# A change to a kernel

A Trainium2 kernel in raw Bass. Each change is traced through the code before it is run; then its result is given, and at the end why.

## The inputs

From the reference program:

~~~python
D_MODEL = 1024
BATCH = 1
SEQ = 512
DEPTH = 1
HEAD_DIM = 64
A_HEADS = D_MODEL // 128
B_HEADS = D_MODEL // 256
C_HEADS = D_MODEL // 256
A_DIM = A_HEADS * HEAD_DIM
B_DIM = B_HEADS * HEAD_DIM
C_DIM = C_HEADS * HEAD_DIM
D_MIX = A_DIM + B_DIM + C_DIM
IN_SPLITS = (A_DIM, A_DIM, A_DIM, A_HEADS, 2 * B_DIM, B_DIM, B_HEADS, B_HEADS, B_DIM, C_DIM, C_DIM, C_DIM, C_DIM)
IN_WIDTH = 3 * A_DIM + A_HEADS + 4 * B_DIM + 2 * B_HEADS + 4 * C_DIM
Q_BLOCK = 128
MLSTM_CHUNK = 64
HGRN_CHUNK = 16
MLSTM_CONV = 4
FFN_CONV = 3
D_FF = ((8 * D_MODEL // 3 + 255) // 256) * 256
EPS = 1e-6
ROPE_THETA = 10000.0
NORM_EPS = 1e-6
DIFF_HEADS = 4
DIFF_HEAD_DIM = 64
DIFF_V_DIM = 2 * DIFF_HEAD_DIM
DIFF_WIDTH = DIFF_HEADS * DIFF_V_DIM
DIFF_QK_COLS = DIFF_HEADS * 2 * DIFF_HEAD_DIM
MLA_HEADS = 4
MLA_NOPE = 128
MLA_ROPE = 64
MLA_V = 128
MLA_Q_RANK = 384
MLA_KV_RANK = 256
MLA_WIDTH = MLA_HEADS * MLA_V
IN_COLS = sum(SPLIT_SIZES)
_drawn_inputs = setup_inputs
def setup_inputs(seed=0):
    out = dict(first_inputs(seed))
    for name, value in second_inputs(seed + 1).items():
        if name != "x":
            out[name + "_2"] = value
    return out
def setup_inputs(seed=0):
    import zlib
    import numpy as np
    out = dict(_drawn_inputs(seed))
    spreads = {}
    factors = {'a_q_g': 5.184,
     'a_k_g': 5.099,
     'out_g': 4.174,
     'norm_ffn_g': 4.647,
     'ffn_conv_b': 4.396,
     'norm_in_2': 3.403,
     'diff_lambda_q1_2': 43.584,
     'diff_lambda_q2_2': 8.0,
     'diff_lambda_k2_2': 8.0,
     'diff_subln_2': 22.538,
     'mla_q_norm_2': 8.0,
     'mla_kv_norm_2': 8.0,
     'diff_lambda_k1_2': 8.0}
    for name, (base, spread) in spreads.items():
        noise = np.random.default_rng([zlib.crc32(name.encode()), seed]).standard_normal(out[name].shape)
        drawn = base * np.exp(spread * noise) if base else spread * noise
        out[name] = __import__('jax').numpy.asarray(drawn.astype(out[name].dtype))
    for name, factor in factors.items():
        out[name] = (out[name] * factor).astype(out[name].dtype)
    return out
~~~

## The kernel

This version passes the check below. Parts that the changes do not touch are left out, as marked.

~~~python
from contextlib import ExitStack
import numpy as np
import concourse.bass as bass
from concourse import mybir
F32 = mybir.dt.float32
F32R = mybir.dt.float32r
BF16 = mybir.dt.bfloat16
I32 = mybir.dt.int32
ACT = mybir.ActivationFunctionType
ALU = mybir.AluOpType
AX = mybir.AxisListType
P = 128
T = 512
NB = T // P
D = 1024
KD = D // P
HD = 64
# ... lines 18 to 23 stand in the diff
HSLOT = 14
EPS = 1e-6
NEG = -1e30
# ... lines 27 to 31 left out
OFF_AQ, OFF_AK, OFF_AV, OFF_AF, OFF_BQK, OFF_BV, OFF_BI, OFF_BF, OFF_BO, OFF_CQ, OFF_CF, OFF_CI, OFF_CG, _ = (
    int(v) for v in np.cumsum([0, 512, 512, 512, 8, 512, 256, 4, 4, 256, 256, 256, 256, 256]))
OFF_DQ, OFF_DK, OFF_DV, OFF_DG, OFF_CQ2, OFF_CKV, OFF_KR, OFF_MG, OFF_GD, OFF_GM, _ = (
    int(v) for v in np.cumsum([0, 512, 512, 512, 512, 384, 256, 64, 512, 1024, 1024]))
# ... lines 36 to 38 left out
                  ("w_bconv", 16), ("g_sub", 1), ("g_aq", 1), ("g_ak", 1), ("b_gate", 1), ("w_fconv", 132),
                  ("b_fconv", 44)]:
    PCOL[_name] = (sum(n for _, n in PCOL.values()), _n)
# ... lines 42 to 48 stand in the diff
    t = np.zeros((P, NCC), np.float32)
    r, c = np.arange(P)[:, None], np.arange(P)[None, :]
    def put(name, value):
        at, n = CCOL[name]
        t[:value.shape[0], at:at + n] = value
    put("ident", np.float32(r == c))
    put("ones", np.ones((P, P), np.float32))
# ... lines 56 to 65 stand in the diff
    freq = np.float32(10000.0) ** (-half / np.float32(64))
    put("freq", np.tile(freq, 4)[:, None].astype(np.float32))
    put("sign", np.where(r % 64 < 32, np.float32(-1), np.float32(1)))
    put("halfpi", np.full((P, 1), np.pi / 2, np.float32))
    return t
def two_blocks(nc, xt_d, w_in_d, b_in_d, w_gate_d, w_out_d, w_up_d, w_down_d, pos_d, w_in2_d, lam_d, w_uq_d, w_ukv_d,
               w_pd_d, w_pm_d, w_out2_d, g_fin_d, par_d, con_d, out_d):
    ctx = ExitStack()
    with ctx:
        base = 1152
        def sb(name, shape, dt, kib):
            return nc.alloc_sbuf_tensor_at(name, shape, dt, offset=base + int(round(kib * KIB)))
        def sem(name):
            return ctx.enter_context(nc.semaphore(name))
        con_in, rest_in, gmix_in, par_in, pos_in, gfin_in = (
            sem(n) for n in ("con_in", "rest_in", "gmix_in", "par_in", "pos_in", "gfin_in"))
        x_back_in = [sem(f"x_back_in{i}") for i in range(2)]
        w_hi_done, w_lo_done = (sem(n) for n in ("w_hi_done", "w_lo_done"))
        act_step, dve_step = (sem(n) for n in ("act_step", "dve_step"))
        x_in = [sem(f"x_in{k}") for k in range(KD)]
        zeros_ready = sem("zeros_ready")
        x_sq, x_sum, x_ss, x_rs, x_hi, x_lo, x_col, z_in = (
            sem(n) for n in ("x_sq", "x_sum", "x_ss", "x_rs", "x_hi", "x_lo", "x_col", "z_in"))
        lb_d, lb_e, nbcf_ready, mask_ready = (sem(n) for n in ("lb_d", "lb_e", "nbcf_ready", "mask_ready"))
        gate_ln, gate_m, gate_rows, gate_cols, negC_ready = (
# ... lines 91 to 98 stand in the diff
        yb_var, yb_rs, yb_n = (sem(n) for n in ("yb_var", "yb_rs", "yb_n"))
        fox_s_mm, fox_m, fox_e, fox_t_mm, fox_pt, fox_v_mm, fox_o_free = (
            sem(n) for n in ("fox_s_mm", "fox_m", "fox_e", "fox_t_mm", "fox_pt", "fox_v_mm", "fox_o_free"))
        ya_sq, ya_var, ya_rs, ya_n, ya_hi, ys_hi, y_lo = (sem(n) for n in ("ya_sq", "ya_var", "ya_rs", "ya_n", "ya_hi", "ys_hi", "y_lo"))
        n_sq, n_acc, n_mm, n_rs, col_mm, n_hi, n_lo = (sem(n) for n in ("n_sq", "n_acc", "n_mm", "n_rs", "col_mm", "n_hi", "n_lo"))
        gate_on, gd_on, gm_on = (sem(n) for n in ("gate_on", "gd_on", "gm_on"))
        zp_zero, conv_g, conv_u, silu_ready, hidden, hid_hi, hid_lo = (
            sem(n) for n in ("zp_zero", "conv_g", "conv_u", "silu_ready", "hidden", "hid_hi", "hid_lo"))
        rot_ready, sin_ready, cos_ready, lam_s, lam_e, lam_done, rope_z, rope_done = (
            sem(n) for n in ("rot_ready", "sin_ready", "cos_ready", "lam_s", "lam_e", "lam_done", "rope_z", "rope_done"))
        dif_s_mm, dif_m, dif_e, dif_c, dif_t_mm, dif_pt, dif_v_mm, dif_o_free = (
            sem(n) for n in ("dif_s_mm", "dif_m", "dif_e", "dif_c", "dif_t_mm", "dif_pt", "dif_v_mm", "dif_o_free"))
        yd_sq, yd_rs, yd_n = (sem(n) for n in ("yd_sq", "yd_rs", "yd_n"))
        lat_sq, lat_rs, lat_t, lat_hi, lat_lo = (sem(n) for n in ("lat_sq", "lat_rs", "lat_t", "lat_hi", "lat_lo"))
        mla_s_mm, mla_m, mla_e, mla_t_mm, mla_pt, mla_v_mm, mla_o_free = (
            sem(n) for n in ("mla_s_mm", "mla_m", "mla_e", "mla_t_mm", "mla_pt", "mla_v_mm", "mla_o_free"))
        o_hi, o_lo = (sem(n) for n in ("o_hi", "o_lo"))
        gated_d, gated_m, merged, m_hi, m_lo = (sem(n) for n in ("gated_d", "gated_m", "merged", "m_hi", "m_lo"))
        ssf_ready, xo_g, f_var, f_rs, out_act, out_dve, out_done = (
            sem(n) for n in ("ssf_ready", "xo_g", "f_var", "f_rs", "out_act", "out_dve", "out_done"))
        raw_in = [sem(f"raw_in{i}") for i in range(2)]
        tile_done = sem("tile_done")
        ring_free = [sem(f"ring_free{i}") for i in range(2)]
        raw = [sb(f"w_raw{i}", [P, SLOT], F32, 8 * i) for i in range(2)]
        whi = [sb(f"w_hi{i}", [P, SLOT], F32R, 16 + 8 * i) for i in range(3)]
        wlo = [sb(f"w_lo{i}", [P, SLOT], F32R, 40 + 8 * i) for i in range(3)]
# ... lines 125 to 132 stand in the diff
        M = 104
        xsq = sb("xsq", [P, KD, T], F32, M)
# ... lines 135 to 144 stand in the diff
        kT = sb("kT", [P, 4, T], F32, M + 36)
        av = sb("av", [P, NB, T], F32, M + 44)
        bqk = sb("bqk", [P, 4, T + 3], F32, M + 52)
        qkB = sb("qkB", [P, 4, T], F32, M + 60.25)
        bv = sb("bv", [P, NB, BH, HD + 1], F32, M + 68.25)
        bo = sb("bo", [P, 2, T], F32, M + 72.5)
        cq = sb("cq", [P, 2, NC, LC + 1], F32, M + 76.5)
        cf = sb("cf", [P, 2, NC, LC], F32, M + 80.75)
        ck = sb("ck", [P, 2, NC, LC], F32, M + 84.75)
        ci = sb("ci", [P, NB, 256], F32, M + 88.75)
# ... lines 155 to 158 left out
        g2 = sb("g2", [96, T], F32, M + 104.75)
        g3 = sb("g3", [96, T], F32, M + 106.75)
        negC = sb("negC", [8, T], F32, M + 108.75)
# ... lines 162 to 168 stand in the diff
        onB = sb("onB", [P, NB, BH, HD], F32, M + 14)
        sqB = sb("sqB", [P, NB, BH, HD], F32, M + 18)
        Pf = [sb(f"Pf{i}", [P, T], F32, M + (52, 54, 66, 68)[i]) for i in range(4)]
        PTs = [sb(f"PTs{i}", [P, T], F32, M + 56 + 2 * i) for i in range(2)]
        on = sb("on", [P, AH, HD], F32, M + 60)
        sqA = sb("sqA", [P, AH, HD], F32, M + 62)
# ... lines 175 to 224 left out
        lamv = sb("lamv", [P, 4, HD], F32, M + 117.75)
        assert M + 118.75 <= (nc.sbuf_usable_end - base) / KIB
        ring = [ctx.enter_context(nc.psum_tensor(f"ring{i}", [P, T], F32)) for i in range(2)]
        bank = [ctx.enter_context(nc.psum_tensor(f"bank{i}", [P, T], F32)) for i in range(6)]
        def cc(name, r=slice(0, P)):
            at, n = CCOL[name]
            return con[r, at:at + n]
        def pc(name, i=0, n=1, r=slice(0, P)):
            return par[r, PCOL[name][0] + i:PCOL[name][0] + i + n]
        ident = cc("ident")
        sm_at = [0]
# ... lines 236 to 242 stand in the diff
        nbcf = sm(2)
        gq8 = sm(1)
        colB = sm(32)
# ... lines 246 to 261 left out
        def chunk(name, *areas):
            parts, at = [], 0
# ... lines 264 to 275 left out
        def tile(name, of=None):
# ... lines 277 to 291 left out
        def stage(*s):
            order.append(s)
# ... lines 294 to 306 left out
        for kind, at in (("a_q", OFF_AQ), ("a_k", OFF_AK), ("a_v", OFF_AV)):
            for i in range(2):
                in_chunk(f"{kind}{i}", at + 256 * i)
        def in_tile(kind, i, of):
            if (kind, i) in tile_at:
                last_use[chunk_of[of]] = tile_at[kind, i]
            else:
                tile((kind, i), of)
            stage(kind, i)
        begun = {}
        def begin(kind, i, until):
            if (kind, i) not in begun:
                tile((kind, i))
            stage("begin", kind, i, begun.get((kind, i), 0), until)
# ... lines 321 to 328 stand in the diff
            first_half(kind, i, of)
            for s in between:
                stage(*s)
            in_tile(kind, i, of)
            for s in after:
# ... lines 334 to 377 left out
        for kind, i, of in (("c_i", 0, "c_i"), ("c_i", 1, "c_i"), ("b_qk", 0, "b_qk0"), ("b_qk", 1, "b_qk0"),
                            ("b_qk", 2, "b_qk1"), ("b_qk", 3, "b_qk1"), ("c_g", 0, "c_g"), ("c_g", 1, "c_g")):
            first_half(kind, i, of)
            stage("hg_win", next(windows))
            if (kind, i) < ("c_g", 0) or kind == "c_i" or (kind, i) == ("c_g", 0):
                products(1)
            in_tile(kind, i, of)
            stage("hg_win", next(windows))
            if kind != "c_g":
                products(1)
            if (kind, i) == ("b_qk", 3):
# ... lines 389 to 436 stand in the diff
        stage("qk_sq", 0)
        def norm(i):
            stage("qk_norm", i)
            if i + 1 < 8:
                stage("qk_sq", i + 1)
        for h, (kind, i, of) in enumerate([("a_q", 3, "a_q1")] + [("a_k", i, f"a_k{i // 2}") for i in range(4)]):
            first_half(kind, i, of)
            if h < BH:
                stage("ml_m", h)
            in_tile(kind, i, of)
# ... lines 447 to 548 left out
        for kind, at in (("dq", OFF_DQ), ("dk", OFF_DK)):
# ... lines 550 to 554 left out
        for kind, at in (("dv", OFF_DV), ("dg", OFF_DG)):
# ... lines 556 to 596 left out
        def rest_of(kind, i):
            of = {"kr": "cq1", "qn": "uqn", "qr": "uqr", "kn": "ukv", "mv": "ukv"}.get(kind, f"{kind}{i // 2}")
# ... lines 599 to 668 left out
        for c, (name, parts, n) in enumerate(chunks):
# ... lines 670 to 680 left out
        def bank_free(name):
            return ring_free[tile_at[name] % 2]
        def drains(name):
            return tile_at[name] // 2 + 1
# ... lines 685 to 687 left out
        def v3(ap, b):
            return ap.rearrange("p (a b) -> p a b", b=b)
# ... lines 690 to 697 left out
            return bank[(0, 1, 3)[(2 * u + m) % 3]]
        def mla_bank(u):
# ... lines 700 to 706 stand in the diff
            x_k = xt_d.rearrange("(k p) t -> p k t", p=P)
            def weights_in(c):
                name, parts, n = chunks[c]
                for at, nk, w, sources in parts:
                    dst = raw[c % 2][:, at:at + nk * w].rearrange("p (k n) -> p k n", k=nk)
                    col = 0
                    for src in sources:
                        sp.dma_start(dst[:, :, col:col + src.shape[2]], src).then_inc(raw_in[c % 2], 16)
                        col += src.shape[2]
            sp.dma_start(xin[:, 0, :], x_k[:, 0, :]).then_inc(x_in[0], 16)
            sp.dma_start(par[:, 0:KD], par_d[:, 0:KD]).then_inc(gmix_in, 16)
# ... lines 718 to 722 left out
            sp.dma_start(con[:, 0:2 * P + 1], con_d[:, 0:2 * P + 1]).then_inc(con_in, 16)
            sp.dma_start(par[:, KD:], par_d[:, KD:]).then_inc(par_in, 16)
            for c, (name, parts, n) in enumerate(chunks):
# ... lines 726 to 728 left out
                if c == 2:
                    sp.dma_start(con[:, 2 * P + 1:], con_d[:, 2 * P + 1:]).then_inc(rest_in, 16)
                    for i, (at, w) in enumerate(((OFF_AV, 512), (OFF_BV, 256), (OFF_CI, 256))):
                        to = (0, 512, 768)[i]
                        sp.dma_start(bias_t[:, to:to + w], b_in_d[at:at + w].partition_broadcast(P)).then_inc(rest_in, 16)
# ... lines 734 to 748 left out
        def _(pe):
# ... lines 750 to 795 left out
            for s in order:
# ... lines 797 to 799 left out
                elif kind == "x_rs":
                    pe.wait_ge(con_in, 16)
                    pe.wait_ge(x_sum, KD - 1)
                    pe.matmul(bank[4][:], cc("ones"), xsq[:, 0, :], start=True, stop=True).then_inc(x_ss, 1)
# ... lines 804 to 813 left out
                elif kind == "gate_cols":
                    pe.wait_ge(gate_rows, 2)
                    pe.wait_ge(hg_dm, 4)
                    for n, src in enumerate((g1, g3)):
                        for b in range(NB):
                            mm = pe.transpose(bank[3][:, 16 * n + 4 * b:16 * n + 4 * b + 4], src[32:36, b * P:b * P + P],
                                              con[32:36, 32:36])
                    mm.then_inc(gate_cols, 1)
                elif kind == "hg_win":
                    j = s[1]
                    n = LC - 1 - j
                    pe.wait_ge(hg_a, n + 1)
                    first = 0 if n == 0 else j
                    row = CCOL["win"][0] + LC - 1 - j
                    for p in range(2):
                        mm = pe.matmul(v3(bank[0][64 * p:64 * p + 64, :], LC)[:, :, first:], con[:, row:row + 64],
                                       v3(Ab[n % 4][:, p, :], LC)[:, :, first:], start=(n == 0), stop=(n == LC - 1))
# ... lines 831 to 886 stand in the diff
                elif kind == "ml_m":
                    h = s[1]
                    if h == 0:
                        pe.wait_ge(hg_done, 2)
# ... lines 891 to 893 left out
                    pe.matmul(bank[0][:], con[32:36, 32 + h:33 + h].broadcast_to([4, P]), g2[32:36, :],
                              start=True, stop=True).then_inc(ml_m_mm, 1)
                elif kind == "ml_s":
                    h = s[1]
# ... lines 898 to 904 stand in the diff
                    for b in range(NB):
                        pe.matmul(score(b), qkB[r, 2 + h // 2, b * P:b * P + P], qkB[r, h // 2, b * P:T],
# ... lines 907 to 955 left out
                elif kind == "fox_v":
# ... lines 957 to 961 left out
                    if qb % 2 == 0 and h % 4 == 0:
                        of = ("a_v", 2 * (h // 4) + qb // 2)
# ... lines 964 to 978 left out
                elif kind == "begin" and s[1] in ("a_v", "b_v", "c_i"):
                    of = f"a_v{s[2] // 2}" if s[1] == "a_v" else s[1]
# ... lines 981 to 1002 left out
                elif kind == "begin":
# ... lines 1004 to 1008 left out
                    col = P * (j % 4)
# ... lines 1010 to 1084 left out
                elif kind == "mv":
# ... lines 1086 to 1088 left out
                    of = [w.rearrange("p k (h n) -> p k h n", h=4) for w in (wh, wl)]
# ... lines 1090 to 1176 left out
                elif kind == "out":
# ... lines 1178 to 1182 left out
                    for e in range(2):
                        b = 2 * i + e
                        t = slice(b * P, b * P + P)
                        to = out[:, 256 * e:256 * e + 256]
                        product(to, [((mH[:, k, t], mL[:, k, t]), (wh[:, k, :], wl[:, k, :])) for k in range(KD)], last=False,
                                before=first if (c, i, e) == (0, 0, 0) else None)
# ... lines 1189 to 1192 left out
        def _(act):
            steps = [0]
            def step():
                steps[0] += 1
                return steps[0]
# ... lines 1198 to 1205 left out
            def A(out, src, func, **more):
                table(func)
                return act.activation(out, src, func, **more)
            for s in order:
# ... lines 1210 to 1242 left out
                elif kind == "c_g":
                    act.wait_ge(bank_free(s), drains(s))
                    A(cg[:, s[1], :], cg[:, s[1], :], ACT.Silu, bias=pc("b_cg", s[1])).then_inc(z_in, 1)
                elif kind == "b_o":
                    act.wait_ge(bank_free(s), drains(s))
                    A(bo[:, s[1], :], bo[:, s[1], :], ACT.Sigmoid, bias=pc("b_bo", s[1])).then_inc(z_in, 1)
                elif kind == "gates":
                    act.wait_ge(bank_free(s), drains(s))
                    A(gz[:], gz[:], ACT.Identity, bias=pc("b_gate", r=slice(0, 96))).then_inc(z_in, 1)
# ... lines 1252 to 1261 left out
                elif kind in ("b_qk", "a_q", "a_k"):
                    i = s[1]
                    dst, b = {"b_qk": (bqk[:, i, 3:T + 3], "b_bqk"), "a_q": (qT[:, i, :], "b_aq"), "a_k": (kT[:, i, :], "b_ak")}[kind]
                    act.wait_ge(bank_free(s), drains(s))
                    A(dst, dst, ACT.Identity, bias=pc(b, i)).then_inc(z_in, 1)
                elif kind == "hg_att_out":
                    act.wait_ge(hg_a_used, LC)
                    act.wait_ge(hg_q, 1)
                    A(attS[:], bank[0][:], ACT.Identity).then_inc(hg_att_s, 1)
                elif kind == "hg_kdT":
                    p = s[1]
# ... lines 1273 to 1282 stand in the diff
                    if n >= 2:
                        act.wait_ge(nrm_done, n - 1)
                    if kind == "hg_sq":
                        act.wait_ge(hg_o_mm, i + 1)
                        for hh in range(2):
                            r = slice(64 * hh, 64 * hh + 64)
                            ins = A(scr[n % 2][r, :], bank[hh][r, :], ACT.Square)
                        ins.then_inc(nrm_sq, 1)
                    else:
                        src = (qT if i < 4 else kT)[:, i % 4, :]
                        of = ("a_q" if i < 4 else "a_k", i % 4)
                        act.wait_ge(z_in, z_at[of])
                        A(scr[n % 2][:], src, ACT.Square).then_inc(nrm_sq, 1)
                elif kind in ("hg_y", "qk_norm"):
                    n = s[1] + (2 if kind == "qk_norm" else 0)
                    act.wait_ge(nrm_mm, n + 1)
                    A(scr[n % 2][:], nrm_bank(n)[:], ACT.Ln, bias=cc("eps"), scale=1.0 / HD).then_inc(act_step, 1)
# ... lines 1300 to 1347 left out
                elif kind == "n_sq":
# ... lines 1349 to 1351 left out
                    before = (KD - 1) * i + max(j - 2, 0)
# ... lines 1353 to 1384 left out
                elif kind in ("dq", "dk", "qr", "kr"):
# ... lines 1386 to 1390 left out
                    for g in range(4):
                        f = g ^ 1
                        ins = A(z[32 * g:32 * g + 32, :], o[32 * f:32 * f + 32, :], ACT.Identity)
# ... lines 1394 to 1474 left out
                elif kind in ("gd_act", "gm_act"):
                    i = s[1]
                    of = (kind[:2], i)
# ... lines 1478 to 1513 left out
        def _(dve):
            steps = [0]
            def step():
                steps[0] += 1
                return steps[0]
            TT, TS, STT, CP = dve.tensor_tensor, dve.tensor_scalar, dve.scalar_tensor_tensor, dve.tensor_copy
            def wide(ap, n):
                return ap.unsqueeze(2).broadcast_to([ap.shape[0], ap.shape[1], n])
# ... lines 1522 to 1524 left out
            for s in order:
# ... lines 1526 to 1543 left out
                elif kind in ("c_f", "c_q"):
# ... lines 1545 to 1547 left out
                    to = cf[:, p] if kind == "c_f" else cq[:, p, :, 0:LC]
# ... lines 1549 to 1552 left out
                elif kind in ("b_qk", "c_g", "b_o", "a_q", "a_k"):
                    i = s[1]
                    dve.wait_ge(tile_done, upto(s))
                    to = {"b_qk": bqk[:, i % 4, 3:T + 3], "c_g": cg[:, i % 2, :], "b_o": bo[:, i % 2, :], "a_q": qT[:, i, :], "a_k": kT[:, i, :]}[kind]
# ... lines 1557 to 1565 left out
                elif kind == "params":
                    dve.wait_ge(rest_in, 80)
                    TS(gq8, pc("g_aq"), HD ** -0.5, None, ALU.mult).then_inc(dve_step, 1)
# ... lines 1569 to 1571 left out
                    CP(identb[:], cc("ident")).then_inc(mask_ready, 1)
                    CP(maskb[:], cc("neg")).then_inc(mask_ready, 1)
                    CP(selb[:], cc("sel")).then_inc(mask_ready, 1)
# ... lines 1575 to 1583 left out
                    TS(lb1, lb, -1.0, 1.0, ALU.mult, ALU.add).then_inc(dve_step, 1)
                    dve.wait_ge(dve_step, step())
                elif kind == "hg_begin":
                    for p in range(2):
                        dve.wait_ge(z_in, z_at["c_f", p])
                        dve.wait_ge(z_in, z_at["c_q", p])
                        TS(cf[:, p], cf[:, p], lb1[:, p:p + 1], lb[:, p:p + 1], ALU.mult, ALU.add).then_inc(dve_step, 1)
                        dve.wait_ge(dve_step, step())
                        TS(ck[:, p], ck[:, p], lb1[:, p:p + 1], None, ALU.mult).then_inc(dve_step, 1)
# ... lines 1593 to 1598 stand in the diff
                    for e in range(2):
                        ins = STT(ci[:, 2 * i + e, :], at_ring(s)[:, 256 * e:256 * e + 256], rs_xcol[:, 2 * i + e:2 * i + e + 1],
                                  bias_t[:, 768:1024], ALU.mult, ALU.add)
                    ins.then_inc(bank_free(s), 1)
                elif kind == "b_v":
                    i = s[1]
                    if i == 0:
                        dve.memset(bv[:, :, :, HD:HD + 1], 1.0).then_inc(dve_step, 1)
                        dve.wait_ge(dve_step, step())
                    dve.wait_ge(tile_done, upto(s))
                    for e in range(2):
                        ins = STT(bv[:, 2 * i + e, :, 0:HD], v3(at_ring(s)[:, 256 * e:256 * e + 256], HD), rs_xcol[:, 2 * i + e:2 * i + e + 1],
                                  v3(bias_t[:, 512:768], HD), ALU.mult, ALU.add)
                    ins.then_inc(bank_free(s), 1)
                elif kind == "a_v":
# ... lines 1614 to 1616 left out
                    for b in (2 * e, 2 * e + 1):
                        at = 256 * (b % 2)
                        ins = STT(av[:, b, 256 * half:256 * half + 256], at_ring(s)[:, at:at + 256], rs_xcol[:, b:b + 1],
                                  bias_t[:, 256 * half:256 * half + 256], ALU.mult, ALU.add)
                    ins.then_inc(bank_free(s), 1)
# ... lines 1622 to 1640 left out
                elif kind == "decay":
# ... lines 1642 to 1645 left out
                    for part in range(3):
                        CP(negT[:], negC[:]).then_inc(dve_step, 1)
                        dve.wait_ge(dve_step, step())
                        CP(negB[32 * part:32 * part + 8, :], negT[:]).then_inc(negC_ready, 1)
# ... lines 1650 to 1656 left out
                elif kind == "hg_att":
                    j = s[1]
                    n = LC - 1 - j
                    if n >= 4:
                        dve.wait_ge(hg_a_used, n - 3)
# ... lines 1662 to 1666 left out
                    d64 = kd[:].rearrange("p h c t -> p (h c) t")
                    t0 = 0 if n == 0 else j
                    TT(Ab[n % 4][:].rearrange("p h (c t) -> p (h c) t", t=LC)[:, :, t0:], q64[:, :, t0:LC],
                       k64[:, :, j:j + 1].broadcast_to([P, 64, LC - t0]), ALU.mult).then_inc(hg_a, 1)
                    TT(d64[:, :, j:j + 1], q64[:, :, LC:LC + 1], k64[:, :, j:j + 1], ALU.mult).then_inc(dve_step, 1)
                    dve.wait_ge(dve_step, step())
                    dve.wait_ge(hg_a, n + 1)
                    m = LC + 1 - j
                    ins = TT(q64[:, :, j:LC + 1], q64[:, :, j:LC + 1], f64[:, :, j:j + 1].broadcast_to([P, 64, m]), ALU.mult)
# ... lines 1676 to 1721 stand in the diff
                    dve.wait_ge(nrm_rs, p + 1)
                    for hh in range(2):
                        r = slice(64 * hh, 64 * hh + 64)
                        TT(scr[p][r, :], bank[hh][r, :], scr[p][r, :], ALU.mult).then_inc(hg_n, 1)
                    dve.wait_ge(hg_n, 2 * p + 2)
                    STT(cg[:, p, :], scr[p][:], pc("g_out", 6 + p), cg[:, p, :], ALU.mult, ALU.mult).then_inc(nrm_done, 1)
                    dve.wait_ge(nrm_done, p + 1)
                    dve.engine_nop().then_inc(hg_done, 1)
                elif kind == "conv":
# ... lines 1731 to 1737 left out
                    for k in range(1, 4):
                        ins = STT(qkB[:, t, :], bqk[:, t, k:k + T], pc("w_bconv", 4 * k + t), qkB[:, t, :], ALU.mult, ALU.add)
                        if k < 3:
                            ins.then_inc(dve_step, 1)
                            dve.wait_ge(dve_step, step())
                    ins.then_inc(conv_b, 1)
# ... lines 1744 to 1912 left out
                elif kind == "rope_tables":
# ... lines 1914 to 1919 left out
                    parts = [6.28125, float(np.float32(two_pi - 6.28125)), 0.0]
# ... lines 1921 to 1948 left out
                    lv = lamv[:].rearrange("p (a b) d -> p a b d", b=2)
# ... lines 1950 to 1985 left out
                elif kind == "dv":
# ... lines 1987 to 1989 left out
                    for b in (2 * e, 2 * e + 1):
                        at = 256 * (b % 2)
                        ins = TS(dv[:, b, 256 * half:256 * half + 256], at_ring(s)[:, at:at + 256], rs_col[:, b:b + 1], None, ALU.mult)
# ... lines 1993 to 2039 left out
                elif kind in ("yd_n", "ym_n"):
                    qb = s[1]
                    own = kind == "yd_n"
# ... lines 2043 to 2124 left out
def kernel(**inputs):
# ... lines 2126 to 2131 left out
    par = _np.zeros((P, NPC), _np.float32)
    def cols(name, v):
        at, n = PCOL[name]
# ... lines 2135 to 2139 left out
    for name, at, n in (("b_aq", OFF_AQ, 512), ("b_ak", OFF_AK, 512), ("b_bqk", OFF_BQK, 512), ("b_bo", OFF_BO, 256),
                        ("b_cq", OFF_CQ, 256), ("b_cf", OFF_CF, 256), ("b_cg", OFF_CG, 256)):
# ... lines 2142 to 2152 left out
    for row, at, n in ((0, OFF_AF, AH), (32, OFF_BI, BH), (64, OFF_BF, BH)):
# ... lines 2154 to 2171 left out
~~~

## The check

Each version is built for the chip and then run in the instruction-level simulator with its race detector on. The run must end, and the outputs must be finite and agree with the reference within bounds. A version can fail by a data race, a semaphore race, a deadlock, NaN or inf, wrong values, a read of memory that it has not written, or a refusal by the build. The simulator fills memory that was never written with NaN and refuses most reads of bytes that still belong to an earlier tile.

## Change 1, to the kernel above

~~~diff
--- before.py
+++ after.py
@@ -18,6 +18,8 @@
 AH, BH, CH = 8, 4, 4
 LC = 16
 NC = T // LC
+SPAN = 64
+NS = T // SPAN
 DFF = 2816
 FT = DFF // P
 FHALF = (12, FT - 12)
@@ -42,7 +44,7 @@
 NPC = sum(n for _, n in PCOL.values())
 CCOL = {}
 for _name, _n in [("ident", 128), ("eps", 1), ("ones", 128), ("blk", 128), ("neg", 128), ("tri", 128), ("chunk", 128),
-                  ("rep", 128), ("win", 96), ("inchunk", 8), ("sel", 8), ("freq", 1), ("sign", 1), ("halfpi", 1)]:
+                  ("rep", 176), ("win", 96), ("sel", 8), ("freq", 1), ("sign", 1), ("halfpi", 1)]:
     CCOL[_name] = (sum(n for _, n in CCOL.values()), _n)
 NCC = sum(n for _, n in CCOL.values())
 def constant_table():
@@ -56,10 +58,9 @@
     put("blk", np.float32(r // HD == c // HD))
     put("neg", np.where(c > r, np.float32(NEG), np.float32(0)))
     put("tri", np.float32(r <= c))
-    put("chunk", np.float32((r // LC == c // LC) & (r <= c)))
-    put("rep", np.float32(r % 32 == c % LC))
+    put("chunk", np.float32((r // SPAN == c // SPAN) & (r <= c)))
+    put("rep", np.float32(r % 32 == np.arange(176)[None, :] % SPAN))
     put("win", np.float32(np.arange(96)[None, :] == LC - 1 + 32 * (r // HD)))
-    put("inchunk", np.float32(r // LC == np.arange(8)[None, :]))
     put("sel", np.float32((r < 72) & (r % 32 == np.arange(8)[None, :])))
     put("eps", np.full((P, 1), EPS, np.float32))
     half = np.arange(0, 64, 2, dtype=np.float32)
@@ -91,8 +92,8 @@
             sem(n) for n in ("gate_ln", "gate_m", "gate_rows", "gate_cols", "negC_ready"))
         hg_a, hg_a_used, hg_q, hg_att_s, hg_kdT_mm, hg_kdT_s = (
             sem(n) for n in ("hg_a", "hg_a_used", "hg_q", "hg_att_s", "hg_kdT_mm", "hg_kdT_s"))
-        hg_vx, hg_u_mm, hg_u_s, hg_scan, hg_rep_mm, hg_dm, hg_in_mm, hg_o_mm, hg_n, hg_done = (
-            sem(n) for n in ("hg_vx", "hg_u_mm", "hg_u_s", "hg_scan", "hg_rep_mm", "hg_dm", "hg_in_mm", "hg_o_mm", "hg_n", "hg_done"))
+        hg_kd, hg_cross_mm, hg_sc, hg_u_mm, hg_u_s, hg_scan, hg_rep_mm, hg_dm, hg_in_mm, hg_o_mm, hg_n, hg_done = (
+            sem(n) for n in ("hg_kd", "hg_cross_mm", "hg_sc", "hg_u_mm", "hg_u_s", "hg_scan", "hg_rep_mm", "hg_dm", "hg_in_mm", "hg_o_mm", "hg_n", "hg_done"))
         nrm_sq, nrm_mm, nrm_rs, nrm_done, qk_done = (sem(n) for n in ("nrm_sq", "nrm_mm", "nrm_rs", "nrm_done", "qk_done"))
         conv_b, qkB_ready, ml_m_mm, ml_w, ml_e, ml_s_mm, ml_p, ml_o_mm, ml_o_s = (
             sem(n) for n in ("conv_b", "qkB_ready", "ml_m_mm", "ml_w", "ml_e", "ml_s_mm", "ml_p", "ml_o_mm", "ml_o_s"))
@@ -125,8 +126,8 @@
         hH = sb("act_hi", [P, KD, T], F32R, 64)
         hL = sb("act_lo", [P, KD, T], F32R, 80)
         con = sb("con", [P, NCC], F32, 96)
-        par = sb("par", [P, NPC], F32, 100)
-        small = sb("small", [P, 300], F32, 101.25)
+        par = sb("par", [P, NPC], F32, 100.25)
+        small = sb("small", [P, 296], F32, 101.25)
         selb = sb("selb", [P, 8], BF16, 102.4375)
         identb = sb("identb", [P, P], BF16, 102.5)
         maskb = sb("maskb", [P, P], BF16, 102.75)
@@ -135,10 +136,10 @@
         rsx = sb("rsx", [P, T], F32, M + 108.75)
         xin = sb("xin", [P, KD, T], F32, M + 60)
         zeros = sb("zeros", [P, T], BF16, M + 113.75)
-        U = [sb(f"U{i}", [P, HD, NC], F32, M + 44 * i) for i in range(2)]
-        Gx = sb("Gx", [P, HD // 2, NC], F32, M + 8)
+        U = [sb(f"U{i}", [P, HD, NS], F32, M + 2 * i) for i in range(2)]
+        Gx = [sb(f"Gx{i}", [P, HD, NS], F32, M + 8 + 2 * i) for i in range(2)]
+        kdE = [sb(f"kdE{i}", [P, 2, NC, LC], F32, M + 44 + 4 * i) for i in range(2)]
         Ab = [sb(f"Ab{i}", [P, 2, T], F32, M + (12, 16, 28, 32)[i]) for i in range(4)]
-        Vx = [sb(f"Vx{i}", [P, 8, HD], F32, M + 12 + 2 * i) for i in range(4)]
         kd = sb("kd", [P, 2, NC, LC], F32, M + 20)
         kdT = sb("kdT", [P, 2, NB, P], F32, M + 24)
         qT = sb("qT", [P, 4, T], F32, M + 28)
@@ -162,7 +163,7 @@
         negB = sb("negB", [P, T], BF16, M + 110.75)
         negT = sb("negT", [8, T], BF16, M + 111.75)
         scr = [sb(f"scr{i}", [P, T], F32, M + 113.75 + 2 * i) for i in range(2)]
-        Dm = [sb(f"Dm{i}", [P, NB, P], F32, M + 80.75 + 2 * i) for i in range(2)]
+        Dm = [sb(f"Dm{i}", [P, NB, P], F32, M + (80.75, 82.75, 86.75, 6)[i]) for i in range(4)]
         attS = sb("attS", [P, T], F32, M + 84.75)
         PM = [sb(f"PM{i}", [P, 1280], F32, M + 5 * i) for i in range(2)]
         Oh = sb("Oh", [P, NB, HD + 1], F32, M + 12)
@@ -236,7 +237,7 @@
         def sm(n):
             at = sm_at[0]
             sm_at[0] += n
-            assert sm_at[0] <= 300
+            assert sm_at[0] <= 296
             return small[:, at:at + n]
         rs_col, rs_xcol = sm(4), sm(4)
         lbd, lbe, lbr, lbp, lb, lb1 = (sm(2) for _ in range(6))
@@ -321,8 +322,8 @@
             begun[kind, i] = until
         att = iter(range(LC - 1, -1, -1))
         def each(kind, *parts):
-            for p, b in parts:
-                stage(kind, p, b)
+            for i in parts:
+                stage(kind, i)
         def first_half(kind, i, of):
             begin(kind, i, 1 if kind in ("c_i", "b_v", "a_v") else KD // 2)
         def two_halves(kind, i, of, between=(), after=()):
@@ -389,48 +390,43 @@
                 stage("conv", 0)
             if (kind, i) == ("c_g", 0):
                 stage("conv", 1)
+        stage("hg_even", 0)
         stage("hg_att_out")
         first_half("b_o", 0, "b_o")
-        each("hg_kdT", (0, 0), (1, 0))
-        each("hg_vx", (0, 0), (0, 1))
+        stage("hg_rep")
+        stage("hg_cross", 0)
+        stage("hg_scale", 0)
+        stage("hg_even", 1)
         in_tile("b_o", 0, "b_o")
         stage("conv", 2)
         first_half("b_o", 1, "b_o")
-        each("hg_u", (0, 0), (0, 1))
-        each("hg_vx", (0, 2), (0, 3))
-        each("hg_rep", (0, 0), (0, 1))
+        each("hg_kdT", 0, 1)
+        stage("hg_cross", 1)
+        stage("hg_scale", 1)
+        each("hg_dm", 0, 1, 2, 3)
         in_tile("b_o", 1, "b_o")
-        each("hg_u", (0, 2), (0, 3))
-        each("hg_vx", (1, 0), (1, 1))
-        stage("hg_scan", 0)
         stage("conv", 3)
         stage("conv_act")
         first_half("b_v", 0, "b_v")
+        each("hg_u", 0, 1)
         stage("hg_in", 0)
         in_tile("b_v", 0, "b_v")
-        each("hg_o", (0, 0), (0, 1))
-        each("hg_u", (1, 0), (1, 1))
-        each("hg_vx", (1, 2), (1, 3))
+        each("hg_scan", 0, 1)
         first_half("b_v", 1, "b_v")
-        each("hg_o", (0, 2), (0, 3))
+        stage("hg_o", 0)
         stage("hg_sq", 0)
         in_tile("b_v", 1, "b_v")
-        each("hg_u", (1, 2), (1, 3))
-        stage("hg_scan", 1)
-        each("hg_rep", (1, 0), (1, 1))
         first_half("a_q", 0, "a_q0")
         stage("hg_y", 0)
         in_tile("a_q", 0, "a_q0")
         stage("gate_math")
         first_half("a_q", 1, "a_q0")
         stage("hg_in", 1)
-        each("hg_o", (1, 0))
         stage("gate_exp")
         in_tile("a_q", 1, "a_q0")
-        each("hg_o", (1, 1))
+        stage("hg_o", 1)
+        stage("hg_sq", 1)
         first_half("a_q", 2, "a_q1")
-        each("hg_o", (1, 2), (1, 3))
-        stage("hg_sq", 1)
         in_tile("a_q", 2, "a_q1")
         stage("gate_cols")
         stage("hg_y", 1)
@@ -700,7 +696,12 @@
             return bank[u % 2]
         def out_bank(name, qb):
             return bank[4 if name == "dif" else 3 + qb % 2]
-        HG = {("u", p, b): p * NB + b for p in range(2) for b in range(NB)}
+        def att_bank(n):
+            return bank[(2, 3, 0, 1)[n]]
+        def by_part(ap, n, w):
+            return ap.rearrange("q (m i t) -> q m i t", i=n, t=w)
+        def spans(ap, g):
+            return ap.rearrange("q p (m h g) t -> q (p m) h g t", h=2, g=g)
         block = ctx.enter_context(nc.Block())
         @block.sync
         def _(sp):
@@ -831,56 +832,68 @@
                     mm.then_inc(hg_a_used, 1)
                 elif kind == "hg_kdT":
                     p = s[1]
-                    pe.wait_ge(hg_q, 1)
+                    pe.wait_ge(hg_kd, 4)
                     for b in range(NB):
                         mm = pe.transpose(bank[4 + p][:, b * P:b * P + P], kd[:, p, 8 * b:8 * b + 8, :], ident)
                     mm.then_inc(hg_kdT_mm, 1)
                 elif kind == "hg_rep":
-                    p, hh = s[1:]
-                    n = 2 * p + hh
                     pe.wait_ge(hg_att_s, 1)
-                    if n >= 2:
-                        pe.wait_ge(hg_dm, n - 1)
-                    at = slice(32 * n, 32 * n + LC)
-                    pe.matmul(bank[2 + hh][:], cc("rep", at), attS[at, :],
-                              start=True, stop=True).then_inc(hg_rep_mm, 1)
+                    for i in range(SPAN // LC):
+                        col = CCOL["rep"][0] + (SPAN - LC * i) % SPAN
+                        for n in range(4):
+                            at = slice(32 * n, 32 * n + LC)
+                            pe.matmul(by_part(att_bank(n), 4, LC)[:, :, i, :], con[at, col:col + P], by_part(attS[at, :], 4, LC)[:, :, i, :],
+                                      start=(i == 0), stop=False)
+                elif kind == "hg_cross":
+                    lv = s[1]
+                    pe.wait_ge(hg_kd, 2 * lv + 1)
+                    if lv >= 1:
+                        pe.wait_ge(hg_sc, lv)
+                    for p in range(2):
+                        for b in range(NB):
+                            for hh in range(2):
+                                r = slice(64 * hh, 64 * hh + 64)
+                                out = att_bank(2 * p + hh)[:, b * P:b * P + P]
+                                to = out.rearrange("q (m h g t) -> q m h g t", h=2, g=1 << lv, t=LC)[:, :, 1, :, :]
+                                late_q = cq[r, p, 8 * b:8 * b + 8, 0:LC].rearrange("q (m h g) t -> q m h g t", h=2, g=1 << lv)[:, :, 1, :, :]
+                                mm = pe.matmul(to, kdE[lv][r, p, 8 * b:8 * b + 8, :], late_q, start=False, stop=(lv == 1 and b == NB - 1))
+                    mm.then_inc(hg_cross_mm, 1)
                 elif kind == "hg_u":
-                    p, b = s[1:]
-                    n = HG["u", p, b]
+                    p = s[1]
                     pe.wait_ge(hg_kdT_s, 2)
-                    pe.wait_ge(hg_vx, n + 1)
-                    if n >= 2:
-                        pe.wait_ge(hg_u_s, n - 1)
-                    for hh in range(2):
-                        mm = pe.matmul(bank[4 + n % 2][64 * hh:64 * hh + 64, :], kdT[:, p, b, 64 * hh:64 * hh + 64],
-                                       Vx[2 * (n % 2) + hh][:], start=True, stop=True)
+                    for b in range(NB):
+                        for e in range(2):
+                            for hh in range(2):
+                                r = slice(64 * e, 64 * e + 64)
+                                c = (2 * p + hh) * HD
+                                mm = pe.matmul(bank[4 + e][64 * hh:64 * hh + 64, 256 * p + HD * b:256 * p + HD * b + HD],
+                                               kdT[r, p, b, 64 * hh:64 * hh + 64], ci[r, b, c:c + HD], start=True, stop=True)
                     mm.then_inc(hg_u_mm, 1)
                 elif kind == "hg_in":
                     p = s[1]
-                    pe.wait_ge(hg_dm, 2 * p + 2)
+                    pe.wait_ge(hg_dm, 4)
                     if p == 1:
                         pe.wait_ge(hg_n, 2)
                     for b in range(NB):
                         for hh in range(2):
                             r = slice(64 * hh, 64 * hh + 64)
                             mm = pe.matmul(bank[hh][r, b * P:b * P + P], ci[:, b, (2 * p + hh) * HD:(2 * p + hh + 1) * HD],
-                                           Dm[hh][:, b, :], start=(b == 0), stop=False)
+                                           Dm[2 * p + hh][:, b, :], start=(b == 0), stop=False)
                     mm.then_inc(hg_in_mm, 1)
                 elif kind == "hg_o":
-                    p, b = s[1:]
+                    p = s[1]
                     pe.wait_ge(hg_scan, p + 1)
-                    for c in range(max(8 * b, 1), 8 * b + 8):
+                    for m in range(1, NS):
                         for hh in range(2):
                             r = slice(64 * hh, 64 * hh + 64)
-                            mm = pe.matmul(bank[hh][r, c * LC:c * LC + LC], U[p][r, :, c - 1], cq[r, p, c, 0:LC],
-                                           start=False, stop=(c == NC - 1))
-                    if b == NB - 1:
-                        mm.then_inc(hg_o_mm, 1)
+                            mm = pe.matmul(v3(bank[hh][r, m * SPAN:m * SPAN + SPAN], LC), U[p][r, :, m - 1], cq[r, p, 4 * m:4 * m + 4, 0:LC],
+                                           start=False, stop=(m == NS - 1))
+                    mm.then_inc(hg_o_mm, 1)
                 elif kind in ("hg_y", "qk_norm"):
                     n = s[1] + (2 if kind == "qk_norm" else 0)
                     pe.wait_ge(nrm_sq, n + 1)
                     if n == 0:
-                        pe.wait_ge(hg_u_s, 2 * NB)
+                        pe.wait_ge(hg_u_s, 4)
                     else:
                         pe.wait_ge(nrm_rs, n)
                     pe.matmul(nrm_bank(n)[:], cc("blk"), scr[n % 2][:], start=True, stop=True).then_inc(nrm_mm, 1)
@@ -898,7 +911,7 @@
                     r = slice(64 * (h % 2), 64 * (h % 2) + 64)
                     if h == 0:
                         pe.wait_ge(hg_dm, 4)
-                        pe.wait_ge(hg_u_s, 2 * NB)
+                        pe.wait_ge(hg_u_s, 4)
                         pe.wait_ge(qkB_ready, 1)
                     else:
                         pe.wait_ge(ml_p, 4 * h)
@@ -1273,10 +1286,11 @@
                     act.wait_ge(hg_kdT_mm, p + 1)
                     A(kdT[:, p].rearrange("p b d -> p (b d)"), bank[4 + p][:], ACT.Identity).then_inc(hg_kdT_s, 1)
                 elif kind == "hg_u":
-                    p, b = s[1:]
-                    n = HG["u", p, b]
-                    act.wait_ge(hg_u_mm, n + 1)
-                    A(U[p][:, :, 8 * b:8 * b + 8], bank[4 + n % 2][:].rearrange("p (c e) -> p e c", e=HD), ACT.Identity).then_inc(hg_u_s, 1)
+                    p = s[1]
+                    act.wait_ge(hg_u_mm, p + 1)
+                    for e in range(2):
+                        A(U[p][:].rearrange("q e (b s) -> q s e b", s=2)[:, e], bank[4 + e][:, 256 * p:256 * p + 256].rearrange("q (b e) -> q e b", e=HD),
+                          ACT.Identity).then_inc(hg_u_s, 1)
                 elif kind in ("hg_sq", "qk_sq"):
                     i = s[1]
                     n = i + (2 if kind == "qk_sq" else 0)
@@ -1593,6 +1607,9 @@
                         dve.wait_ge(dve_step, step())
                     dve.memset(cq[:, :, :, LC:LC + 1], 1.0).then_inc(dve_step, 1)
                     dve.wait_ge(dve_step, step())
+                    for i in range(2):
+                        dve.memset(spans(kdE[i][:], 1 << i)[:, :, 1], 0.0).then_inc(dve_step, 1)
+                        dve.wait_ge(dve_step, step())
                 elif kind == "c_i":
                     i = s[1]
                     dve.wait_ge(tile_done, upto(s))
@@ -1676,46 +1693,44 @@
                     if j == 0:
                         ins.then_inc(hg_q, 1)
                         dve.wait_ge(hg_q, 1)
-                        for p in range(2):
-                            dve.memset(cq[:, p, 0, LC:LC + 1], 0.0).then_inc(dve_step, 1)
-                            dve.wait_ge(dve_step, step())
                     else:
                         ins.then_inc(dve_step, 1)
                         dve.wait_ge(dve_step, step())
-                elif kind == "hg_rep":
-                    p, hh = s[1:]
-                    n = 2 * p + hh
-                    dve.wait_ge(hg_rep_mm, n + 1)
-                    if p >= 1:
-                        dve.wait_ge(hg_in_mm, p)
-                    TT(Dm[hh][:], v3(bank[2 + hh][:], P), cc("chunk").unsqueeze(1).broadcast_to([P, NB, P]), ALU.mult).then_inc(hg_dm, 1)
-                elif kind == "hg_vx":
-                    p, b = s[1:]
-                    n = HG["u", p, b]
-                    if n >= 2:
-                        dve.wait_ge(hg_u_mm, n - 1)
-                    of = ("c_i", b // 2)
-                    dve.wait_ge(bank_free(of), drains(of))
-                    if n == 0:
-                        dve.wait_ge(hg_a_used, LC)
-                    for hh in range(2):
-                        c = (2 * p + hh) * HD
-                        ins = TT(Vx[2 * (n % 2) + hh][:], ci[:, b, c:c + HD].unsqueeze(1).broadcast_to([P, 8, HD]),
-                                 wide(cc("inchunk"), HD), ALU.mult)
-                    ins.then_inc(hg_vx, 1)
+                elif kind == "hg_even":
+                    lv = s[1]
+                    g = 1 << lv
+                    even = spans(kd[:], g)[:, :, 0]
+                    if lv == 0:
+                        dve.wait_ge(hg_q, 1)
+                    CP(spans(kdE[lv][:], g)[:, :, 0], even).then_inc(hg_kd, 1)
+                    dve.wait_ge(hg_kd, 2 * lv + 1)
+                    after = spans(cq[:], g)[:, :, 1, g - 1, LC:LC + 1].unsqueeze(2).broadcast_to([P, NC // g, g, LC])
+                    TT(even, even, after, ALU.mult).then_inc(hg_kd, 1)
+                    dve.wait_ge(hg_kd, 2 * lv + 2)
+                elif kind == "hg_scale":
+                    lv = s[1]
+                    g = 1 << lv
+                    dve.wait_ge(hg_cross_mm, lv + 1)
+                    odd = spans(cq[:], g)[:, :, 1]
+                    before = spans(cq[:], g)[:, :, 0, g - 1, LC:LC + 1].unsqueeze(2).broadcast_to([P, NC // g, g, LC + 1])
+                    TT(odd, odd, before, ALU.mult).then_inc(hg_sc, 1)
+                    dve.wait_ge(hg_sc, lv + 1)
+                    if lv == 1:
+                        for p in range(2):
+                            dve.memset(cq[:, p, 3, LC:LC + 1], 0.0).then_inc(dve_step, 1)
+                            dve.wait_ge(dve_step, step())
+                elif kind == "hg_dm":
+                    n = s[1]
+                    dve.wait_ge(hg_cross_mm, 2)
+                    TT(Dm[n][:], v3(att_bank(n)[:], P), cc("chunk").unsqueeze(1).broadcast_to([P, NB, P]), ALU.mult).then_inc(hg_dm, 1)
                 elif kind == "hg_scan":
                     p = s[1]
-                    CP(Gx[:], cq[:, p, :, LC:LC + 1].rearrange("p c o -> p o c").broadcast_to([P, HD // 2, NC])).then_inc(dve_step, 1)
-                    dve.wait_ge(dve_step, step())
-                    dve.wait_ge(hg_u_s, NB * (p + 1))
-                    g = Gx[:].rearrange("p e c -> p (e c)")
-                    for e in range(2):
-                        u = U[p][:, 32 * e:32 * e + 32, :].rearrange("p e c -> p (e c)")
-                        ins = dve.tensor_tensor_scan(u, g, u, 0.0, ALU.mult, ALU.add)
-                        if e == 0:
-                            ins.then_inc(dve_step, 1)
-                            dve.wait_ge(dve_step, step())
-                    ins.then_inc(hg_scan, 1)
+                    last = cq[:, p, :, LC:LC + 1].rearrange("q (m c) o -> q c o m", c=4)[:, 3]
+                    CP(Gx[p][:], last.broadcast_to([P, HD, NS])).then_inc(dve_step, 1)
+                    dve.wait_ge(dve_step, step())
+                    dve.wait_ge(hg_u_s, 2 * (p + 1))
+                    u = U[p][:].rearrange("q e m -> q (e m)")
+                    dve.tensor_tensor_scan(u, Gx[p][:].rearrange("q e m -> q (e m)"), u, 0.0, ALU.mult, ALU.add).then_inc(hg_scan, 1)
                     dve.wait_ge(hg_scan, p + 1)
                 elif kind == "hg_y":
                     p = s[1]
~~~

### Trace

1. The hunks in order.
   - Constants: SPAN=64, NS=8. `rep` becomes 176 wide, `inchunk` goes, `chunk` masks 64-wide spans.
   - Semaphores: `hg_vx` goes; `hg_kd`, `hg_cross_mm`, `hg_sc` arrive.
   - Layout: `par` at 100.25, `small` 296 columns, `U` and `Gx` 2 KiB each, new `kdE` at M+44/48, `Vx` gone, four `Dm`.
   - Order: `hg_even`, `hg_cross`, `hg_scale`, `hg_dm` staged; `hg_u`, `hg_o`, `hg_scan` per pair p.
   - PE: `hg_rep`, `hg_cross`, `hg_u`, `hg_in`, `hg_o` over banks 0 to 5.
   - ACT: `hg_u` evacuation. DVE: `kdE` memsets and the new kinds.

2. Space. NCC was 1012 and becomes 1012+48-8 = 1052 columns, 4208 bytes; `con` has 4.25 KiB = 4352 bytes. `small` takes 1184 bytes from 101.25 KiB and ends at 102.40625, below `selb` at 102.4375. `par` now has 1024 bytes, 256 columns; the printed tail sums to 196 and the head of the list is left out, so this stays unsettled. The number of `sm` columns used is also unprinted.

3. Overlays. Does `kdE` (M+44..52) hit live data at `hg_begin`? `xsq` ends at M+16, `xin` starts at M+60, `bqk` at M+52, and `av` (M+44) is written in later stages. `Dm[3]` at M+6..8 sits between `U[1]` (ends M+4) and `Gx[0]` (M+8). `PM` covers it later, and the PE `ml_m` waits `hg_done` 2, which follows `hg_in` 1. `Dm[2]` at M+86.75 lies after `attS` (84.75..86.75), in `ck`, whose last DVE read precedes `hg_q`. No overlap found among the printed buffers.

4. `hg_rep`. Row 32n+j of `attS` holds key offset j. For i=1, `(SPAN - LC * i) % SPAN` is 48, so output partition s takes row (s+48)%64. Only s%64 in 16..31 lands on rows 0..15, and i=1 therefore fills only the diagonal block of chunk 1. For i=0 the offset is 0, for i=3 it is 16, and the largest slice is 48+128=176, the table width. `start=(i == 0)` clears each bank's bits and writes 128 columns; i=1..3 find clear bits and overwrite, as the Trainium skill's PSUM page describes. After i=3 all 512 columns have their bit set. Bank 0 was drained by ACT: `pe.wait_ge(hg_att_s, 1)`. Off-diagonal blocks are zero.

5. Decay bookkeeping. After the sixteen `hg_att` trips, `cq[..., LC]` is G_c, the chunk's product, and `kd` is decayed to its chunk's end. Level 0: `kdE[0]` takes even chunks, then `kd` even is multiplied by G of the odd neighbour. `hg_scale` 0 multiplies odd q and its LC column by G of the even one. Level 1: `kd` chunks 0,1 are multiplied by column LC of chunk 3, now G2·G3, and q of 2,3 by G0·G1. The shapes agree: [P,32,1,16] at level 0, [P,16,2,16] at level 1. The reset at `cq[:, p, 3, LC]` comes after both levels. These factors are right.

6. Waits. DVE `hg_even` 0 reaches `hg_kd` 2; PE cross 0 needs 1; DVE `hg_scale` 0 needs `hg_cross_mm` 1; `hg_even` 1 reaches `hg_kd` 4. PE `hg_kdT` needs 4, cross 1 needs `hg_kd` 3 and `hg_sc` 1, and `hg_dm` needs cross 2. Each is produced earlier in the stage order, so no cycle appears. The removed `Vx` waits guarded `Vx`; the new `hg_u` reads `ci` after `hg_kdT_s` 2. That chain runs back through `hg_kd` 4 on DVE, which comes after the `c_i` writes in DVE order; `bank_free` waits in `hg_vx` covered the same writes.

7. `hg_cross`: which pairs of chunks receive a product? Level 0, b=0, g=1: the stationary operand is `kdE[0][r, p, 0:8, :]`, 128 keys with chunks 0,2,4,6 nonzero. The moving operand is `late_q` with m=0..3: query chunks 1,3,5,7, 64 columns. The single matmul forms every key chunk against every query chunk: (0,1), (0,3), (0,5), (0,7), (2,1), (2,3) and so on. Level 0 should supply only (0,1), (2,3), (4,5), (6,7).

8. Does the mask remove the rest? `Dm` is multiplied by `(r // SPAN == c // SPAN) & (r <= c)`. Pair (2,1), keys 32..47 and queries 16..31, fails r<=c. Pair (0,5), queries 80..95, fails the span test. Pair (0,3), keys 0..15 and queries 48..63, has span 0 on both sides and r<=c: it is kept. Pair (4,7) is kept likewise.

9. What should (0,3) hold? Level 1, g=2, has keys 0,1,4,5 and queries 2,3,6,7. It adds for (0,3) k decayed by G1, times q decayed by G2: the complete right value. Level 0 has already added kd0·q3 without G1·G2. No later line subtracts it. The surplus is finite and, for a late key of chunk 0 and an early query of chunk 3, as strong as an adjacent-token term. It recurs in every span, for all four heads, reaches `hg_in` through `Dm`, then `cg` and the mixed output.

10. `hg_u`, PE. Rows 64e go to bank 4+e, head hh to partitions 64hh, columns 256p+64b; span 2b+e matches ACT's view `"q e (b s) -> q s e b"`. Each `start=True` clears bits only, and nothing accumulates there. But p=1 waits only on `hg_kdT_s`, so PE may write bank 4 columns 256..511 while ACT, after `hg_u_mm` 1, reads columns 0..255. The bytes are disjoint, yet the Trainium skill's PSUM page says a collision is per bank and quadrant. Nothing printed orders the two, so this is a bank hazard on hardware. Whether the race detector flags disjoint columns is not shown.

11. `hg_scan`, `hg_o`. `Gx[p]` is [P,64,8] and the scan runs 512 long with a zero at each span 0. `hg_o` m=1..7 uses `U[p][r, :, m - 1]` with q decayed from span start, into columns 64m..64m+63. `hg_in` waits `hg_dm` 4 before reusing banks 0 and 1. Correct.

12. Weighing. The surplus product for (0,3) and (4,7) is certain on every schedule and gives finite wrong numbers. The unordered use of banks 4 and 5 is the rival, met earlier if the detector works by bank rather than by bytes. The forecast is wrong values, with a bank conflict as the second possibility.

Verdict before the run: it gives wrong values (chance of passing: 6 in 100).

### Result

The version failed with a data race.

~~~text
PsumBankConflict: PSUM bank conflict (core 0): Activation READ(bank4) and the earlier PE WRITE(bank4) both use PSUM bank 6, partitions 0-31, and nothing orders them: the earlier instruction is PE instruction #573 and engine Activation is only synchronized with PE instructions through #560.
Prior Instruction I-1103 :  PE Matmult out=[dt.float32@bank4_set+448:[[512, 64], [1, 64]]] in=[dt.float32@ci_91_set+896:[[1024, 64], [1, 64]], dt.float32@kdT_80_set+896:[[1024, 64], [1, 64]]] start_tensor_calc=True stop_tensor_calc=True tile_size=(64, 64) tile_position=(0, 0) 
Current Instruction I-6766 : ACT Activation wait:S[hg_u_mm]>=1 out=[dt.float32@U0_69_set:[[512, 128], [2, 256]]] in=[dt.float32@bank4_set:[[512, 128], [1, 64], [64, 4]], 0, 1, 0] func=ActivationFunctionType.Identity  update:S[hg_u_s]++1
~~~

## Trying a fix

Step 10: PE #573, `bank4_set+448`, is pair 1's `hg_u` product, unordered with ACT's `hg_u_mm` >= 1 read. PE must await `hg_u_s` 2; that covers banks 4 and 5. Steps 7 to 9: `hg_cross` 0 must also pair only adjacent chunks, so each key block needs its own product.

~~~diff
--- before.py
+++ after.py
@@ -854,12 +854,17 @@
                             for hh in range(2):
                                 r = slice(64 * hh, 64 * hh + 64)
-                                out = att_bank(2 * p + hh)[:, b * P:b * P + P]
-                                to = out.rearrange("q (m h g t) -> q m h g t", h=2, g=1 << lv, t=LC)[:, :, 1, :, :]
-                                late_q = cq[r, p, 8 * b:8 * b + 8, 0:LC].rearrange("q (m h g) t -> q m h g t", h=2, g=1 << lv)[:, :, 1, :, :]
-                                mm = pe.matmul(to, kdE[lv][r, p, 8 * b:8 * b + 8, :], late_q, start=False, stop=(lv == 1 and b == NB - 1))
+                                g = 1 << lv
+                                for c in range(0, 8, 2 * g):
+                                    at = b * P + c * LC
+                                    to = att_bank(2 * p + hh)[c * LC:(c + 2 * g) * LC, at + g * LC:at + 2 * g * LC]
+                                    k = 8 * b + c
+                                    mm = pe.matmul(v3(to, LC), kdE[lv][r, p, k:k + 2 * g, :], cq[r, p, k + g:k + 2 * g, 0:LC],
+                                                   start=False, stop=(lv == 1 and b == NB - 1))
                     mm.then_inc(hg_cross_mm, 1)
                 elif kind == "hg_u":
                     p = s[1]
                     pe.wait_ge(hg_kdT_s, 2)
+                    if p >= 1:
+                        pe.wait_ge(hg_u_s, 2 * p)
                     for b in range(NB):
                         for e in range(2):
~~~

ACT finishes both pair 0 reads before PE writes pair 1, and those reads need only `hg_u_mm` 1, so no cycle forms. Level 0 now writes 32 key partitions by 16 query columns, level 1 64 by 32, all onto sums that `hg_rep` opened. Starts at partitions 0, 32, 64 and 96 are aligned. The risks are a refusal of a 64-row, 32-column PE tile and an overlay in left-out lines; a pass is the likelier outcome. Chance of passing: 80 in 100.

The patched version passed the check.

The pass confirms the patched version in the simulator; it was not run on a chip. The wait cures the bank fault and gives up the overlap of pair 1's products with pair 0's evacuation. Making ACT wait for `hg_u_mm` 2 would also order them. The `hg_cross` hunk keeps both levels but issues more, smaller products. Neither hunk ran alone, so the need for this one rests on the code. Only level 0 needed the split: at level 1 the `chunk` mask already removes every unwanted pair, so not every key block needed its own product.

## Why change 1 failed

The deciding rule stands in the Trainium skill's PSUM page: accesses by two engines must be ordered by bank and quadrant, not by address. That page measures a TensorE write against a ScalarE read at disjoint columns: an error is raised and the reader mostly gets wrong data. A chip is exposed to that harm whenever the two overlap. The kernel before the change alternated `bank[4 + n % 2]` and held PE with `pe.wait_ge(hg_u_s, n - 1)`.

The trace in hindsight. Step 10 found the pair, then left it at "Whether the race detector flags disjoint columns is not shown". Step 12 ranked it below the values for that reason. The stated check counts unordered access as a failure, and step 10 had already cited the bank-and-quadrant rule. Such a conflict stops the run before any output is compared.

Step 6 was incomplete. It spoke of removed `Vx` waits and missed the removed `if n >= 2: pe.wait_ge(hg_u_s, n - 1)`, which had held PE off a bank that ACT was reading. Listing that wait beside the new `hg_u` branch would have shown the gap.

Step 4 also went too far with "Off-diagonal blocks are zero" and with its claim that i=1 fills only the diagonal block. `rep` repeats every 64 columns, so the query columns of chunk 1 also receive values at the key partitions of chunk 5. The `chunk` mask removes them, so this did no harm.

The second fault, of steps 7 to 9, follows from the code. Its effect was not seen, because the first run stopped at the conflict. The patched version lacks it: at level 0 each product takes the 32 key partitions of one pair of chunks and the queries of its odd chunk, so (0,3) and (4,7) receive nothing there.

To carry over. When a change merges per-block PSUM outputs into column ranges of one bank, check that each evacuation is ordered against every other engine's access, read or write, to that bank and quadrant. List the removed waits that used to free the bank.
